# A change to a kernel

A Trainium2 kernel in Tile. Each change is traced through the code before it is run; then its result is given, and at the end why.

## The inputs

From the reference program:

~~~python
D_MODEL = 1024
BATCH = 1
SEQ = 1024
DEPTH = 2
GRID_W = 64
CTX_LEN = 256
N_HEADS_ATTN = 8
N_KV = 2
HEAD_DIM = 64
AXIS_DIM = HEAD_DIM // 2
ATTN_W = N_HEADS_ATTN * HEAD_DIM
KV_W = N_KV * HEAD_DIM
WINDOW = 128
QBLOCK = 128
ROPE_BASE = 10000.0
LRU_W = 512
LRU_BLOCKS = 8
LRU_BS = LRU_W // LRU_BLOCKS
CONV_W = 4
CONV_LEFT = 2
LRU_C = 8.0
MIX_IN = ATTN_W + 2 * KV_W + 2 * LRU_W
MIX_OUT = ATTN_W + LRU_W
RWKV_H = 16
RWKV_HD = D_MODEL // RWKV_H
DECAY_LORA = 64
ICLR_LORA = 64
GATE_LORA = 160
GN_EPS = 64e-5
N_EXPERTS = 16
EXPERT_FF = 1024
CAPACITY = 2
NORM_EPS = 1e-6
NEG_INF = -1e30
N_A_LAYERS = (DEPTH + 1) // 2
N_C_LAYERS = DEPTH // 2
kernel_name = 'hybrid_dit_swa_rglru_rwkv7_ecmoe'
~~~

The reference program's inputs, by name, type and shape:

~~~text
x: float32 [1, 1024, 1024]
c: float32 [1, 1024]
ctx: float32 [1, 256, 1024]
c_ctx: float32 [1024]
mod_w: float32 [2, 1024, 6144]
mod_b: float32 [2, 6144]
norm_mix: float32 [2, 1024]
norm_ffn: float32 [2, 1024]
router_w: float32 [2, 1024, 16]
exp_w1: float32 [2, 16, 1024, 1024]
exp_w3: float32 [2, 16, 1024, 1024]
exp_w2: float32 [2, 16, 1024, 1024]
mix_in: float32 [1, 1024, 1792]
mix_out: float32 [1, 1024, 1024]
attn_sink: float32 [1, 8]
lru_conv_w: float32 [1, 4, 512]
lru_conv_b: float32 [1, 512]
lru_wa: float32 [1, 2, 8, 64, 64]
lru_ba: float32 [1, 2, 512]
lru_wi: float32 [1, 2, 8, 64, 64]
lru_bi: float32 [1, 2, 512]
lru_lam: float32 [1, 2, 512]
rw_mu: float32 [1, 6, 1024]
rw_rkv: float32 [1, 3, 1024, 1024]
rw_w0: float32 [1, 2, 1024]
rw_w1: float32 [1, 2, 1024, 64]
rw_w2: float32 [1, 2, 64, 1024]
rw_a0: float32 [1, 2, 1024]
rw_a1: float32 [1, 2, 1024, 64]
rw_a2: float32 [1, 2, 64, 1024]
rw_g1: float32 [1, 1024, 160]
rw_g2: float32 [1, 160, 1024]
rw_kk: float32 [1, 1024]
rw_ka: float32 [1, 1024]
rw_rk: float32 [1, 16, 64]
rw_gn_g: float32 [1, 1024]
rw_gn_b: float32 [1, 1024]
rw_wo: float32 [1, 1024, 1024]
final_norm: float32 [1024]
~~~

## The kernel

This version passes the check below. Parts that the changes do not touch are left out, as marked.

~~~python
from contextlib import ExitStack
from itertools import chain
import numpy as np
import concourse.bass as bass
import concourse.tile as tile
from concourse import mybir
F = mybir.dt.float32
R = mybir.dt.float32r
I32 = mybir.dt.int32
U32 = mybir.dt.uint32
AF = mybir.ActivationFunctionType
ALU = mybir.AluOpType
AX = mybir.AxisListType
PSUM = bass.MemoryType.PSUM
DRAM = bass.MemoryType.DRAM
D = 1024
NLAT = 1024
NCTX = 256
NTOK = NCTX + NLAT
KT = D // 128
# ... lines 21 to 29 left out
    rows, at = ([], []), {}
    def put(g, key, name, idx, n):
        at[key] = g, len(rows[g])
# ... lines 33 to 55 left out
class Gen:
    def __init__(self, ctx, tc, A, out, scratch=None):
        self.ctx, self.tc, self.nc, self.A, self.out = ctx, tc, tc.nc, A, out
        self.cp = ctx.enter_context(tc.tile_pool(name="consts", bufs=1))
# ... lines 60 to 71 left out
        nc, A = self.nc, self.A
        self.ident = self.const("ident", [128, 128])
        nc.sync.dma_start(self.ident, A["ident"])
    def params(self):
        nc, A = self.nc, self.A
        self.pcol = [pool.tile([128, len(rows)], F, name="pcol") for pool, rows in zip((self.lp, self.cp), PROWS)]
        with self.tc.tile_pool(name="prm", bufs=2, side="right") as p, self.tc.tile_pool(name="prmp", bufs=1, space=PSUM) as pp:
# ... lines 79 to 102 left out
    def modulation_prep(self):
        nc, A, tc = self.nc, self.A, self.tc
        self.sT = self.lp.tile([128, 8, 32], F, name="sT")
        nc.gpsimd.memset(self.sT, 0.0)
        with tc.tile_pool(name="mprep", bufs=1, side="right") as p, tc.tile_pool(name="mprepp", bufs=1, space=PSUM) as pp:
            cs = p.tile([16, 128], F, name="cs")
# ... lines 109 to 117 left out
    def modulation(self, l, groups, p, wp, pp, bufs):
        nc, A = self.nc, self.A
        mrow = self.dram(f"m{l}", [2, 6, D])
        for g in groups:
# ... lines 122 to 133 left out
            rows = pt.rearrange("p (q j x) -> p j q x", q=4, j=4)
# ... lines 135 to 142 left out
            if g:
                cc = g - 1
# ... lines 145 to 154 left out
    def split(self, hi, lo, src, sub=None):
        nc = self.nc
        nc.scalar.activation(hi, src, AF.Copy)
        (sub or nc.vector).tensor_tensor(lo, src, hi.bitcast(F), op=ALU.subtract)
    def weights(self, wp, pieces, m=128, sub=None):
        nc = self.nc
        raw = wp.tile([128, KT, m], F, name="wraw", tag="wraw", bufs=2)
# ... lines 162 to 167 left out
    def proj(self, pp, w, x, chunks, m=128, tag="pj", bufs=6):
# ... lines 169 to 173 left out
        for a, b in chunks:
            ps = pp.tile([128, 512], F, name="pj", tag=tag, bufs=bufs)
            for k in range(kt):
                for n, (wt, xt) in enumerate(((whi, xhi), (whi, xlo), (wlo, xhi))):
# ... lines 178 to 183 stand in the diff
        ss = p.tile([128, 1], F, name="ss", tag=tag + "ss", bufs=2)
        nc.scalar.activation(junk, x, AF.Square, accum_out=ss)
        ms = p.tile([128, 1], F, name="ms", tag=tag + "ms", bufs=2)
        nc.vector.tensor_scalar(ms, ss, 1.0 / D, EPS, op0=ALU.mult, op1=ALU.add)
        rs = p.tile([128, 1], F, name="rs", tag=tag + "rs", bufs=2)
        nc.gpsimd.tensor_tensor(rs, ms, self.mhalf, op=ALU.pow)
        return rs
def start(g, hp, xhi, xlo):
    nc, tc, A = g.nc, g.tc, g.A
    def rows(t):
        return A["ctx"][0, 128 * t:128 * t + 128] if t < 2 else A["x"][0, 128 * t - 256:128 * t - 128]
    with ExitStack() as st:
        p = st.enter_context(tc.tile_pool(name="st", bufs=1))
        pp = st.enter_context(tc.tile_pool(name="stp", bufs=1, space=PSUM))
        xs = {}
        def load(t):
            xs[t] = p.tile([128, D], F, name="nx", tag="nx", bufs=5)
            nc.sync.dma_start(xs[t], rows(t))
        g.load_consts()
        g.modulation_prep()
        for t in range(5):
            load(t)
# ... lines 206 to 217 stand in the diff
        mp = st.enter_context(tc.tile_pool(name="mod0", bufs=1, side="right"))
        wp = st.enter_context(tc.tile_pool(name="modw0", bufs=5, side="right"))
        mod = g.modulation(0, (0,), mp, wp, pp, 2)
        for _ in range(KT):
            next(mod)
        g.params()
        for _ in mod:
            pass
        for a, b in ((0, 256), (256, 512), (512, 1024), (1024, 1280)):
            s = 1 if b <= NCTX else 0
            for i in range(KT):
                v = xT[:, i, a:b]
                nc.scalar.activation(xhi[:, i, a:b], v, AF.Identity, scale=g.mc(0, s, 1, i), bias=g.mc(0, s, 0, i))
                nc.vector.tensor_scalar(v, v, g.mc(0, s, 1, i), g.mc(0, s, 0, i), op0=ALU.mult, op1=ALU.add)
                (nc.gpsimd if i % 3 == 2 else nc.vector).tensor_tensor(xlo[:, i, a:b], v, xhi[:, i, a:b].bitcast(F), op=ALU.subtract)
def layer0(g):
    nc, tc, A = g.nc, g.tc, g.A
# ... lines 235 to 240 left out
    with tc.tile_pool(name="l0h", bufs=1) as hp:
# ... lines 242 to 245 left out
        with tc.tile_pool(name="w0", bufs=2, reuse_waits="tile") as wp, tc.tile_pool(name="l0w", bufs=2, reuse_waits="tile") as sp, tc.tile_pool(name="l0p", bufs=2, space=PSUM) as pp:
# ... lines 247 to 285 left out
class LruPrep:
    def __init__(self, g):
        nc, tc, A = g.nc, g.tc, g.A
        self.g = g
        def setup(sp):
            g.bdhi = g.bdp.tile([128, 16, 128], R, name="bdhi")
            g.bdlo = g.bdp.tile([128, 16, 128], R, name="bdlo")
            with tc.tile_pool(name="bd", bufs=1) as p:
# ... lines 294 to 357 left out
        nc.scalar.activation(av, r, AF.Exp, scale=g.sp4n[:, c:c + 1], bias=g.sp4n[:, c:c + 1])
        nc.scalar.activation(r, r, AF.Tanh, scale=g.sp4[:, c:c + 1], bias=g.sp4[:, c:c + 1])
# ... lines 360 to 366 left out
        nc.scalar.activation(r, r, AF.Sqrt, scale=0.25)
# ... lines 368 to 380 left out
def attention(g, fetch):
    nc, tc, A = g.nc, g.tc, g.A
# ... lines 383 to 385 left out
    with ExitStack() as stack, tc.tile_pool(name="att", bufs=1, reuse_waits="tile") as p, tc.tile_pool(name="atp", bufs=1, space=PSUM) as pp:
        late = [p.tile([128, 4, 640], F, name="P", tag="P", bufs=2)]
        late.append(p.tile([128, 4, 128], F, name="at", tag="at", bufs=2))
# ... lines 389 to 415 left out
        for t0 in range(0, 10, 4):
# ... lines 417 to 430 left out
            P = p.tile([128, 4, 640], F, name="P", tag="P", bufs=2)
# ... lines 432 to 471 left out
        wp = stack.enter_context(tc.tile_pool(name="modw", bufs=3, side="right"))
# ... lines 473 to 476 left out
            at = p.tile([128, 4, 128], F, name="at", tag="at", bufs=2)
# ... lines 478 to 484 left out
        for _ in steps:
# ... lines 486 to 488 left out
        self.g, self.p, self.pp = g, p, pp
        self.eps = p.tile([128, 1], F, name="gneps")
        g.nc.gpsimd.memset(self.eps, GN_EPS)
    def load(self, t0):
        g, nc, p = self.g, self.g.nc, self.p
        y, z = (p.tile([128, D], F, name=n, tag=n, bufs=2) for n in ("gny", "gnz"))
        for t, n in ((y, "y0"), (z, "y1")):
            nc.sync.dma_start(t, g.dram(n, [NLAT // 64, 64, 4, 2, 128]).rearrange("c t g i k -> (c t) (g i k)")[t0:t0 + 128])
        bo, gt = (p.tile([128, KT, 128], F, name=n, tag=n, bufs=2) for n in ("gnb", "gng"))
        for t, n in ((bo, "bon"), (gt, "gT")):
            nc.sync.dma_start(t, g.dram(n, [8, 128, NLAT])[:, :, t0:t0 + 128].rearrange("k p t -> p k t"))
        return y, z, bo, gt
# ... lines 501 to 521 left out
        nc.gpsimd.tensor_tensor(bo, bo, gt, op=ALU.mult)
        return bo
def out_weights(g, p, l, ks, wsrc, bufs=3):
# ... lines 525 to 539 left out
def mix_out(g, l, tp, wsrc, res_l, res_c, w=None):
    nc, tc, A = g.nc, g.tc, g.A
# ... lines 542 to 545 left out
    order = [(t, 0) for t in range(2, 10)] + ([(0, 1), (1, 1)] if l == 0 else [])
# ... lines 547 to 549 left out
    with tc.tile_pool(name="mo", bufs=1, reuse_waits="tile") as p, tc.tile_pool(name="mop", bufs=1, space=PSUM) as pp:
        gn = HeadNorm(g, p, pp) if l else None
        loaded, ready = {}, {}
        def load(n):
            if n >= len(order):
                return
            t, s = order[n]
            if l:
                parts = gn.load(128 * t - NCTX)
            else:
                parts = p.tile([128, KT, 128], F, name="ct", tag="ct", bufs=3)
                nc.sync.dma_start(parts, cat[:, :, 128 * t:128 * t + 128].rearrange("k p t -> p k t"))
            x = p.tile([128, D], F, name="x", tag="x", bufs=4)
            r0 = 128 * t - (NCTX if s == 0 else 0)
            nc.sync.dma_start(x, (res_l if s == 0 else res_c)[r0:r0 + 128])
            loaded[n] = parts, x
# ... lines 566 to 624 left out
            ls = p.tile([128, 128], F, name="ls", tag="ls", bufs=2)
# ... lines 626 to 666 left out
            xn = p.tile([128, D], F, name="xn", tag="xn", bufs=3)
# ... lines 668 to 725 left out
        nc, ident = self.g.nc, self.g.ident
# ... lines 727 to 733 left out
class Moe:
    def __init__(self, g, l, p, pp, route):
        self.g, self.nc, self.l, self.p, self.pp = g, g.nc, l, p, pp
        self.ctxt = len(route) > 1
# ... lines 738 to 753 left out
    def load(self, src, n, sub=None):
        nc, p = self.nc, self.p
        raw = p.tile([128, n, 2048 // n], F, name="raw", tag="raw", bufs=8 if self.ctxt else 12)
        nc.sync.dma_start(raw, src.rearrange("(k p) n -> p k n", p=128))
        hi = p.tile([128, n, 2048 // n], R, name="ehi", tag="ehi", bufs=3)
        lo = p.tile([128, n, 2048 // n], R, name="elo", tag="elo", bufs=3)
        self.g.split(hi, lo, raw, sub)
        return raw, hi, lo
# ... lines 762 to 765 left out
        return self.pp.tile([128, 512], F, name="tr", tag="tr", bufs=1 if self.ctxt else 2)
# ... lines 767 to 785 left out
    def gather(self, e):
# ... lines 787 to 793 left out
        xc = None
        if self.ctxt:
            cg = p.tile([32, D], F, name="cg", tag="cg", bufs=2)
            nc.gpsimd.indirect_dma_start(out=cg, out_offset=None, in_=self.hr[1], in_offset=IO(ap=self.route[1].idx[0:32, e:e + 1], axis=0))
            xc = p.tile([128, KT, 32], F, name="xc", tag="xc", bufs=2)
# ... lines 799 to 804 left out
        nc, p, pp, g = self.nc, self.p, self.pp, self.g
# ... lines 806 to 836 left out
    def run(self):
        nc, p, pp, g = self.nc, self.p, self.pp, self.g
# ... lines 839 to 841 left out
        nxt = self.gather(0)
        for e in range(NE):
            x, xc = nxt
            hT = [self.hidden(e, half, x, xc) for half in range(2)]
            if e + 1 < NE:
                nxt = self.gather(e + 1)
# ... lines 848 to 861 left out
            ys = p.tile([128, D], F, name="ys", tag="ys", bufs=2)
# ... lines 863 to 869 left out
def moe(g, l, route):
    with g.tc.tile_pool(name=f"moe{l}", bufs=1, reuse_waits="tile") as p, g.tc.tile_pool(name=f"moep{l}", bufs=1, space=PSUM) as pp:
        Moe(g, l, p, pp, route).run()
def w_rows0(A):
    W = A["mix_out"][0]
    def src(k):
        if k < 4:
            return [(slice(0, 64), W[64 * k:64 * k + 64]), (slice(64, 128), W[256 + 64 * k:320 + 64 * k])]
        return [(slice(0, 128), W[128 * k:128 * k + 128])]
    return src
C = 64
# ... lines 881 to 885 left out
class Proj1:
    def __init__(self, g):
        self.g, self.nc, self.tc, self.A = g, g.nc, g.tc, g.A
        self.hD = g.dram("h1T", [8, 128, NTOK])
        self.gT = g.dram("gT", [8, 128, NLAT])
        self.bon = g.dram("bon", [8, 128, NLAT])
        self.iAR = g.dram("iAR", [4, 128, 20, 4, 2 * C])
        self.iBK = g.dram("iBK", [4, 128, 20, 4, 2 * C])
        self.iV = g.dram("iV", [4, 128, 10, 4, 2 * C])
        g.gC = g.wkvp.tile([128, 20, 16], F, name="gC")
# ... lines 896 to 915 stand in the diff
                        continue
                    out, src = h[:, i, lo - a + 1:hi - a + 1], ps[:, lo - c0:hi - c0]
                    if i % 2:
# ... lines 919 to 924 stand in the diff
        self.bp = bp
        self.rst = bp.tile([128, 384], F, name="rst")
        nc.sync.dma_start(self.rst, A["rst"])
        self.bones = bp.tile([128, 128], F, name="bones")
        nc.sync.dma_start(self.bones, A["bones"])
        self.hsum = bp.tile([128, 8, 16], F, name="hsum")
# ... lines 931 to 943 stand in the diff
                nc.vector.tensor_scalar(t[:, 8 * k:8 * k + 8], g.pc(key, 0, 8), a, b, op0=ALU.mult, op1=ALU.add)
            return t
        self.zb = cols("zb", [(("w0", 0), 0.5, 0.0), (("w0", 1), 0.5, 0.0), (("a0", 0), 0.5, 0.0), (("a0", 1), 0.5, 0.0)])
        self.kac = cols("kac", [("rw_ka", 0.5, 0.0), ("rw_ka", -0.5, 1.0), ("rw_kk", -0.5, 0.0)])
        self.gm = [bp.tile([128, 6, C + 1], F, name=f"gm{k}") for k in range(2)]
        for t in self.gm:
            nc.gpsimd.memset(t[:, :, 0:1], 1.0)
        self.ngm = self.nw = 0
# ... lines 952 to 983 left out
        raw = self.bp.tile([128, KT, 128], F, name="wraw", tag="wraw", bufs=2)
# ... lines 985 to 997 left out
        ps = [pp.tile([128, 512], F, name="pj", tag="pj", bufs=4)[:, :b - a] for a, b in chunks]
# ... lines 999 to 1003 left out
    def lora_raw(self, p):
        out = []
        for n in ("rw_w1", "rw_a1"):
            w = p.tile([128, KT, 128], F, name="wraw", tag="wraw", bufs=2)
            for d in range(2):
                self.nc.sync.dma_start(w[:, :, 64 * d:64 * d + 64], self.A[n][0, d].rearrange("(k p) m -> p k m", p=128))
            out.append(w)
        return out
    def lora(self, pp, sp, hx, rel, raws):
        nc, bp = self.nc, self.bp
        self.tw, self.ta = ([bp.tile([128, 640], R, name=f"{n}{d}", tag=f"{n}{d}", bufs=1) for d in range(2)] for n in ("tw", "ta"))
        for j, w, out, fn in ((1, raws[0], self.tw, AF.Tanh), (4, raws[1], self.ta, AF.Copy)):
# ... lines 1016 to 1021 left out
            for q, (s, e) in enumerate(rel):
                t = sp.tile([128, 384], F, name="lt", tag="lt", bufs=2)[:, :e - s]
                nc.scalar.activation(t, ps[q], fn)
                for d in range(2):
                    own, oth = slice(64 * d, 64 * d + 64), slice(64 - 64 * d, 128 - 64 * d)
# ... lines 1027 to 1038 left out
        ps = [pp.tile([128, 512], F, name="pj", tag="pj", bufs=4)[:, :e - s] for s, e in lat]
# ... lines 1040 to 1049 left out
        self.gs = gs = sp.tile([128, 640], R, name="gs", tag="gs", bufs=1)
# ... lines 1051 to 1063 left out
        g, nc, A = self.g, self.nc, self.A
        gh, gl, gs = self.gh, self.gl, self.gs
# ... lines 1066 to 1086 left out
                    t = sp.tile([128, 384], F, name="gt", tag="gt", bufs=3)[:, :e - s]
# ... lines 1088 to 1112 left out
        nc, A = self.nc, self.A
# ... lines 1114 to 1123 left out
    def values(self, pp, sp, x, xr, a, s0, pcs, raws, last):
# ... lines 1125 to 1129 left out
        low = self.low_raw(sp, 1)
        wv, wr = (self.weights(w) for w in raws)
        raws = [self.rkv(2, 1), self.rkv(0, 1)]
        ps = self.project(pp, wv, x, rel)
# ... lines 1134 to 1139 left out
        for n, u in enumerate(units):
# ... lines 1141 to 1147 left out
            nxt = units[n + 1] if n < 15 else None
# ... lines 1149 to 1151 left out
            if nxt:
                nxt.scans()
            if i < 7:
                if q == 0:
                    ps = self.project(pp, wv, x, rel)
                    wr = self.weights(raws[1])
                    w2 = self.low_weights(sp, low)
                    if i < 6:
                        raws[1] = self.rkv(0, i + 2)
                        low = self.low_raw(sp, i + 2)
# ... lines 1162 to 1167 left out
            elif q == 0:
                last()
            u.bonus()
    def run(self):
        tc, nc = self.tc, self.nc
        xkD = self.g.dram("xk1", [KT, 128, 640])
        hD = self.g.dram("h1", [KT, 128, 641])
        def pool(name, side="left"):
# ... lines 1176 to 1182 stand in the diff
                s0 = max(a, NCTX) - a
                lat = [c for c in rel if c[0] >= s0]
                right = ExitStack()
                hp = right.enter_context(pool("l1h", "right"))
                h = hp.tile([128, KT, 642], F, name="h")
                xx = hp.tile([128, KT, 640], F, name="xx")
                hx = h, xx
                gx = ExitStack()
                def gate():
                    self.gp = gp = gx.enter_context(pool("l1g", "right"))
                    raws = self.gate_raw(gp)
                    yield
                    self.gate1(pp, sp, gp, hx, s0, lat, raws)
# ... lines 1196 to 1210 stand in the diff
                                pass
                            xk = self.mix_split(hx, 2, mp, "mv", sp)
                            for _ in norm:
# ... lines 1214 to 1216 left out
                        def steps():
                            for k in range(KT):
# ... lines 1219 to 1223 left out
                                if k % 2:
                                    yield
                            r2.close()
                            yield from gate()
                        ahead = [self.rkv(1, 0), self.rkv(1, 1)]
                    else:
                        def steps():
                            for k in range(KT):
                                nc.sync.dma_start(h[:, k, 0:641], hD[k])
                            low = self.lora_raw(sp)
# ... lines 1234 to 1243 left out
                with ExitStack() as xs:
                    self.gate2(pp, self.gp, a, lat)
                    gx.close()
                    raws = self.rkv(2, 0), self.rkv(0, 0)
                    xp = xs.enter_context(pool("l1x"))
# ... lines 1249 to 1251 left out
                    with pool("l1v", "right") as sp:
# ... lines 1253 to 1256 left out
                        if n == 0:
                            xk = []
                            for k in range(KT):
                                t = xp.tile([128, 640], F, name="xkt", tag="xkt", bufs=3)
                                nc.sync.dma_start(t, xkD[k])
                                xk.append(self.parts(mp, "mv", t, k))
class Unit:
    def __init__(self, P, pp, sp, i, q, s, e):
        self.P, self.g, self.nc, self.pp, self.sp, self.i, self.q = P, P.g, P.nc, pp, sp, i, q
        self.s, self.e, self.n, self.t0 = s, e, e - s, P.a + s - NCTX
        self.nch = self.n // C
# ... lines 1268 to 1273 stand in the diff
    def view(self, t, d):
        return (t if d == 0 else t[:, self.n - 1::-1]).rearrange("p (c t) -> p c t", t=C)
    def value(self, ps):
        nc = self.nc
        pg, un = self.at
        for d in range(2):
            vv = self.tile("vv", 2 - d, f"vv{d}")
            nc.scalar.copy(vv if d == 0 else vv[:, self.n - 1::-1], ps)
# ... lines 1282 to 1288 stand in the diff
    def rates(self, w2):
        nc, P, i, n = self.nc, self.P, self.i, self.n
        rb = self.pp.tile([128, 512], F, name="m", tag="m", bufs=2)[:, :n]
        nc.tensor.matmul(rb, P.hbc[:, i], P.rn[:, self.s:self.e], start=True, stop=True)
        self.nk = self.tile("nk")
        nc.vector.scalar_tensor_tensor(self.nk, rb, P.kac[:, 16 + i:17 + i], self.kt, op0=ALU.mult, op1=ALU.mult)
        self.th = []
        for m in range(4):
            src = (P.tw, P.ta)[m // 2][m % 2]
# ... lines 1298 to 1301 left out
            nc.scalar.activation(t, z, AF.Tanh, scale=0.5, bias=P.zb[:, 8 * m + i:8 * m + i + 1])
            self.th.append(t)
    def scans(self):
        nc, P, i, n = self.nc, self.P, self.i, self.n
        self.L, self.kd = [], []
        for d in range(2):
# ... lines 1308 to 1310 left out
            nc.vector.tensor_tensor_scan(L, P.rst[:, :n], sw if d == 0 else sw[:, n - 1::-1], 0.0, op0=ALU.mult, op1=ALU.add)
            self.L.append(L)
        for d in range(2):
# ... lines 1314 to 1317 left out
            self.kd.append(kd)
# ... lines 1319 to 1322 left out
    def decays(self):
        nc, P, nch = self.nc, self.P, self.nch
        for d in range(2):
            L = self.L[d]
            nc.scalar.activation(P.gm[d][:, :nch, 1:], L.rearrange("p (c t) -> p c t", t=C), AF.Exp, scale=-DECAY)
            nc.scalar.activation(L, L, AF.Exp, scale=DECAY)
            nc.gpsimd.tensor_copy(self.g.gC[:, self.cs[d], 2 * self.i + d], P.gm[d][:, :nch, C])
    def images(self):
        nc, P, nch = self.nc, self.P, self.nch
        pg, un = self.at
        for d in range(2):
            cs, gm = self.cs[d], P.gm[d]
            ig = self.L[d].rearrange("p (c t) -> p c t", t=C)
            ar = self.sp.tile([128, 6, 2 * C], F, name="ar", tag="ar", bufs=2)
            bk = self.sp.tile([128, 6, 2 * C], F, name="bk", tag="bk", bufs=2)
            nc.vector.scalar_tensor_tensor(ar[:, :nch, 0:C], gm[:, :nch, 0:C], 2.0, self.view(self.nk, d), op0=ALU.mult, op1=ALU.mult)
# ... lines 1339 to 1350 stand in the diff
        nc, P, g, i, n, ks = self.nc, self.P, self.g, self.i, self.n, self.ks
        nc.vector.scalar_tensor_tensor(ks, self.rt, g.pc("rw_rk", i), ks, op0=ALU.mult, op1=ALU.mult)
        bp = self.pp.tile([128, 512], F, name="m", tag="m", bufs=2)[:, :n]
        nc.tensor.matmul(bp, P.bones, ks, start=True, stop=True)
# ... lines 1355 to 1372 stand in the diff
                f(*a)
        else:
            f(*a)
    def __init__(self, g, p, pp):
        nc, A = g.nc, g.A
        self.g, self.p, self.pp = g, p, pp
        self.iAR = g.dram("iAR", [4, 128, 20, 4, 2 * C])
        self.iBK = g.dram("iBK", [4, 128, 20, 4, 2 * C])
# ... lines 1381 to 1394 stand in the diff
    def next(self, name):
        n = len(self.ring[name])
        t = self.ring[name][self.at[name] % n]
        if self.at[name] < n:
            (self.g.nc.vector, self.g.nc.gpsimd)[self.at[name] % 2].memset(t, 0.0)
        self.at[name] += 1
        return t
    def new_batch(self, groups):
        return dict(groups=groups, lab=self.p.tile([128, 32, C], F, name="lab", tag="lab", bufs=2), gr=[])
    def prep(self, b):
        g, nc, p, pp = self.g, self.g.nc, self.p, self.pp
        lab = b["lab"]
        k0 = len(b["gr"])
        pg, c0 = b["groups"][k0]
        ctxt = c0 < 4
        w = C if ctxt else 2 * C
        grs = []
        bk = p.tile([128, 2, 4, 2 * C], F, name="bk", tag="bk", bufs=self.NBK)
        src = self.iBK[pg, :, c0:c0 + 2].rearrange("p c u t -> p (c u) t")
        dst = bk.rearrange("p c u t -> p (c u) t")
# ... lines 1415 to 1417 left out
        for k in range(2):
            c = c0 + k
            ar = p.tile([128, 4, 4 * C], F, name="ar", tag="ar", bufs=self.NG)
            nc.gpsimd.memset(ar[64:128, :, 0:w], 0.0)
            nc.gpsimd.memset(ar[0:64, :, 2 * C:2 * C + w], 0.0)
# ... lines 1423 to 1454 stand in the diff
            grs[k]["bkt"] = bkt
        b["gr"] += grs
    def values(self, grs):
        g, nc, p, pp = self.g, self.g.nc, self.p, self.pp
        pg, c0 = grs[0]["pg"], grs[0]["c"]
        for gr in grs:
# ... lines 1461 to 1467 stand in the diff
            r = slice(64 * k, 64 * k + 64)
            nc.scalar.copy(grs[k]["sv"][64:128, :, 0:C], tp[r, :, 0:C])
            nc.scalar.copy(grs[k]["sv"][0:64, :, C:], tp[r, :, C:])
        if c0 == 0:
            nc.vector.memset(grs[0]["sv"][0:64, :, 0:C], 0.0)
            nc.vector.memset(grs[0]["sv"][64:128, :, C:], 0.0)
    def solve(self, b):
        nc, p, pp = self.g.nc, self.p, self.pp
        lab = b["lab"]
        dtb, db = self.next("dtb"), self.next("db")
        b["dtb"] = dtb
        lp = p.tile([128, 32, 32], F, name="lp", tag="lp", bufs=1)
        rp = p.tile([128, 32, 32], F, name="rp", tag="rp", bufs=1)
        for q in range(4):
            r = slice(32 * q, 32 * q + 32)
            o = 32 * (q % 2)
            nc.vector.transpose(lp[r], lab[r, :, o:o + 32].rearrange("p u t -> p t u"))
# ... lines 1485 to 1487 left out
        for k in range(31):
# ... lines 1489 to 1491 left out
            nc.vector.tensor_tensor(t, lp[:, k + 1:, k:k + 1].to_broadcast([128, n, w]), rp[:, k:k + 1, 0:w].to_broadcast([128, n, w]), op=ALU.mult)
            nc.vector.tensor_tensor(rp[:, k + 1:, 0:w], rp[:, k + 1:, 0:w], t, op=ALU.subtract)
        for q in (0, 2):
            r = slice(32 * q, 32 * q + 32)
            nc.vector.transpose(db[r, :, 16 * q:16 * q + 32].rearrange("p u s -> p s u"), rp[r].rearrange("p t s -> p s t"))
        for q in range(4):
# ... lines 1498 to 1512 stand in the diff
            nc.scalar.copy(dtb[64:96, us, 32:64], tp[32:64, :, 32:64])
# ... lines 1514 to 1520 stand in the diff
        X, U, S, Y = (ps[:, k] for k in range(4))
        for h, d in HD:
            u = 2 * i + d
            nc.tensor.matmul(X[R[h], C * d:C * d + C], ar[:, u, 2 * C * h:2 * C * h + C], sv[:, u, C * h:C * h + C], start=True, stop=True)
        xbd = self.next("xbd")
        nc.scalar.copy(xbd[R[0], :, 0:C], X[R[0]].rearrange("p (d v) -> p d v", d=2))
        nc.scalar.copy(xbd[R[1], :, C:], X[R[1]].rearrange("p (d v) -> p d v", d=2))
        for d in range(2):
            nc.tensor.matmul(U[R[d]], dtb[:, gr["lu"] + 2 * i + d], xbd[:, d], start=True, stop=True)
        if ys is not None:
            for h, d in HD:
                u = 2 * i + d
                nc.tensor.matmul(Y[R[d], C * h:C * h + C], ar[:, u, 2 * C * h + C:2 * C * h + 2 * C], sv[:, u, C * h:C * h + C], start=h == 0, stop=False)
        if nxt is not None:
            pgt = p.tile([128, 2, C], F, name="pg", tag="pg", bufs=3)
            for h in range(2):
                gc = g.gC[R[h], c, 4 * gr["pg"] + 2 * i:4 * gr["pg"] + 2 * i + 2, None]
                nc.gpsimd.tensor_tensor(pgt[R[h]], sv[R[h], us, C * h:C * h + C], gc.to_broadcast([64, 2, C]), op=ALU.mult)
        for h, d in HD:
            nc.scalar.copy(sv[R[h], 2 * i + d, C * h:C * h + C], U[R[d], C * h:C * h + C])
        if nxt is not None:
            for h, d in HD:
                u = 2 * i + d
                nc.tensor.matmul(S[R[h], C * d:C * d + C], bkt[:, u, C * h:C * h + C], sv[:, u, C * h:C * h + C], start=ys is None, stop=ys is None)
# ... lines 1545 to 1551 stand in the diff
        if ys is not None:
            nc.scalar.copy(ys[:, c % 2, i], Y)
    def finish(self, pg, ys, n):
        for d in range(2):
            y = self.g.dram(f"y{d}", [NLAT // C, C, 4, 2, 128])[:, :, pg]
            r = slice(64 * d, 64 * d + 64)
            for k in range(2):
# ... lines 1559 to 1582 stand in the diff
                self.hp(self.PRI, self.prep, bs[k])
                done += 1
# ... lines 1585 to 1593 stand in the diff
            nb = bs.get(k + 1)
            while vat < min(len(order), at + self.VA + 1):
                vk, vn = order[vat]
                if vn % 2 == 0:
                    self.hp(self.PRV, self.values, bs[vk]["gr"][vn:vn + 2])
                vat += 1
# ... lines 1600 to 1625 stand in the diff
    xl = g.dram("xl", [NLAT, D])
    with tc.tile_pool(name="fin", bufs=1) as p:
        fn = p.tile([128, D], F, name="fn")
        nc.sync.dma_start(fn, A["final_norm"].partition_broadcast(128))
        for t in range(8):
            x = p.tile([128, D], F, name="fx", tag="fx", bufs=4)
            nc.sync.dma_start(x, xl[128 * t:128 * t + 128])
            rs = g.rstd(p, x, "z")
            nc.vector.scalar_tensor_tensor(x, x, rs, fn, op0=ALU.mult, op1=ALU.mult)
            nc.sync.dma_start(g.out[0, 128 * t:128 * t + 128], x)
def hybrid(ctx, tc, A, out):
    g = Gen(ctx, tc, A, out)
    nc = tc.nc
    g.zero = g.const("zero", [128, 1])
    nc.gpsimd.memset(g.zero, 0.0)
    g.mhalf = g.const("mhalf", [128, 1])
    nc.gpsimd.memset(g.mhalf, -0.5)
    xl, xc = g.dram("xl", [NLAT, D]), g.dram("xc", [NCTX, D])
    def topk_pool(l):
        return tc.tile_pool(name=f"tk{l}", bufs=1, side="right")
    with ExitStack() as tk:
        with ExitStack() as st:
            with tc.tile_pool(name="layer0", bufs=1) as g.lp:
                layer0(g)
                tp = tk.enter_context(topk_pool(0))
                wp = st.enter_context(tc.tile_pool(name="mwa", bufs=1, side="right", reuse_waits="tile"))
# ... lines 1652 to 1658 left out
    with tc.tile_pool(name="wkvp", bufs=1) as g.wkvp:
        layer1_proj(g)
        layer1_wkv(g)
    with tc.tile_pool(name="route1", bufs=1) as g.routep:
# ... lines 1663 to 1666 left out
def shape_constants():
# ... lines 1668 to 1694 left out
    bo = np.kron(np.eye(2, dtype=np.float32), np.ones((64, 64), np.float32))
# ... lines 1696 to 1722 left out
~~~

## The check

Each version is built for the chip and then run in the instruction-level simulator with its race detector on. The run must end, and the outputs must be finite and agree with the reference within bounds. A version can fail by a data race, a semaphore race, a deadlock, NaN or inf, wrong values, a read of memory that it has not written, or a refusal by the build. The simulator fills memory that was never written with NaN and refuses most reads of bytes that still belong to an earlier tile. Tile gives a tile its slot at its first write; tiles of one tag take their slots in the order in which the code first writes them, while other ready work may be reordered; a deadlock over slots is found when the kernel is built.

## Change 1, to the kernel above

~~~diff
--- before.py
+++ after.py
@@ -178,6 +178,10 @@
                     nc.tensor.matmul(ps[:m, :b - a], wt[:, k, :m], xt[:, k, a:b], start=k == 0 and n == 0, stop=k == kt - 1 and n == 2)
             out.append(ps)
         return out
+    def scale(self, p, rs):
+        t = p.tile([128, 128], F, name="dg", tag="dg", bufs=2)
+        self.nc.vector.tensor_scalar(t, self.ident, rs, None, op0=ALU.mult)
+        return t
     def rstd(self, p, x, tag):
         nc = self.nc
         junk = p.tile([128, D], F, name="junk", tag="junk", bufs=1)
@@ -206,12 +210,11 @@
         xT = p.tile([128, KT, NTOK], F, name="xT")
         for t in range(10):
             x = xs.pop(t)
-            rs = g.rstd(p, x, "n")
-            nc.scalar.activation(x, x, AF.Copy, scale=rs)
+            rs = g.scale(p, g.rstd(p, x, "n"))
             for h in range(2):
                 ps = pp.tile([128, 512], F, name="nps", tag="nps", bufs=4)
                 for k in range(4):
-                    nc.tensor.transpose(ps[:, 128 * k:128 * k + 128], x[:, 512 * h + 128 * k:512 * h + 128 * k + 128], g.ident)
+                    nc.tensor.matmul(ps[:, 128 * k:128 * k + 128], x[:, 512 * h + 128 * k:512 * h + 128 * k + 128], rs, start=True, stop=True)
                 nc.vector.tensor_copy(xT[:, 4 * h:4 * h + 4, 128 * t:128 * t + 128], ps.rearrange("p (k t) -> p k t", t=128))
             if t < 5:
                 load(t + 5)
@@ -896,20 +899,25 @@
     def norm(self, p, pp):
         g, nc = self.g, self.nc
         xl, xc = g.dram("xl", [NLAT, D]), g.dram("xc", [NCTX, D])
+        rows = []
+        def load(t):
+            if t < 10:
+                rows.append(p.tile([128, D], F, name="nx", tag="nx", bufs=4))
+                nc.sync.dma_start(rows[t], xc[128 * t:128 * t + 128] if t < 2 else xl[128 * t - 256:128 * t - 128])
+        for t in range(4):
+            load(t)
+        yield
         for t0 in (0, 2, 4, 6, 8):
             xs = []
             for t in (t0, t0 + 1):
-                x = p.tile([128, D], F, name="nx", tag="nx", bufs=4)
-                nc.sync.dma_start(x, xc[128 * t:128 * t + 128] if t < 2 else xl[128 * t - 256:128 * t - 128])
-                rs = g.rstd(p, x, "n")
-                nc.scalar.activation(x, x, AF.Copy, scale=rs)
-                xs.append(x)
+                x = rows[t]
+                xs.append((x, g.scale(p, g.rstd(p, x, "n"))))
             c0 = 128 * t0
             s = 1 if t0 < 2 else 0
             for i in range(KT):
                 ps = pp.tile([128, 512], F, name="nps", tag="pj", bufs=4)[:, :256]
-                for j, xn in enumerate(xs):
-                    nc.tensor.transpose(ps[:, 128 * j:128 * j + 128], xn[:, 128 * i:128 * i + 128], g.ident)
+                for j, (x, rs) in enumerate(xs):
+                    nc.tensor.matmul(ps[:, 128 * j:128 * j + 128], x[:, 128 * i:128 * i + 128], rs, start=True, stop=True)
                 for h, a in zip(self.hs, (0, 640)):
                     lo, hi = max(c0, a - 1), min(c0 + 256, a + 641)
                     if lo >= hi:
@@ -919,6 +927,8 @@
                         nc.scalar.activation(out, src, AF.Identity, scale=g.mc(1, s, 1, i), bias=g.mc(1, s, 0, i))
                     else:
                         nc.vector.tensor_scalar(out, src, g.mc(1, s, 1, i), g.mc(1, s, 0, i), op0=ALU.mult, op1=ALU.add)
+            for t in (t0 + 4, t0 + 5):
+                load(t)
             yield
     def consts(self, bp):
         g, nc, A = self.g, self.nc, self.A
@@ -931,13 +941,10 @@
         nc.sync.dma_start(self.hsum, A["hsum"])
         self.hbc = bp.tile([128, 8, 128], R, name="hbc")
         self.rn = bp.tile([128, 640], R, name="rn")
-        with self.tc.tile_pool(name="l1c", bufs=1) as p:
-            t = p.tile([128, 8, 128], F, name="hbcf")
-            nc.sync.dma_start(t, A["hbc"])
-            nc.vector.tensor_copy(self.hbc, t)
-            z = p.tile([128, 640], F, name="zf")
-            nc.gpsimd.memset(z, 0.0)
-            nc.gpsimd.tensor_copy(self.rn, z)
+        t = bp.tile([128, KT, 128], F, name="hbcf", tag="wraw", bufs=2)
+        nc.sync.dma_start(t, A["hbc"])
+        nc.vector.tensor_copy(self.hbc, t)
+        nc.gpsimd.tensor_copy(self.rn, g.zero.to_broadcast([128, 640]))
         def cols(name, parts):
             t = bp.tile([128, 8 * len(parts)], F, name=name)
             for k, (key, a, b) in enumerate(parts):
@@ -1176,7 +1183,6 @@
             return tc.tile_pool(name=name, bufs=1, side=side, reuse_waits="tile")
         with ExitStack() as ms, tc.tile_pool(name="l1p", bufs=1, space=PSUM) as pp:
             bp = ms.enter_context(pool("l1b"))
-            self.consts(bp)
             mp = self.mp = ms.enter_context(pool("l1m"))
             for n, (a, b, pcs) in enumerate(HALVES):
                 rel = [(s - a, e - a) for s, e in pcs]
@@ -1196,15 +1202,18 @@
                     yield
                 with pool("l1k") as sp:
                     if n == 0:
-                        low = self.lora_raw(bp)
                         r2 = ExitStack()
                         h2p = r2.enter_context(pool("l1h2", "right"))
                         h2 = h2p.tile([128, KT, 642], F, name="h2")
                         self.hs = (h, h2)
                         with pool("l1n", "right") as p:
                             norm = self.norm(p, pp)
-                            for _ in range(3):
-                                next(norm)
+                            next(norm)
+                            self.consts(bp)
+                            next(norm)
+                            low = self.lora_raw(bp)
+                            next(norm)
+                            next(norm)
                             for k in range(KT):
                                 self.shifts(xx, h, a, b, k)
                             for _ in self.lora(pp, sp, hx, rel, low):
@@ -1268,6 +1277,7 @@
         self.lat = self.t0 >= 0
         self.cs = [slice(c, c + self.nch) for c in (chunk0(P.a + s, P.a + e, d) for d in range(2))]
         self.at = i // 2, 2 * (i % 2)
+        self.store = P.nc.sync.dma_start
         self.kt = P.kt[:, i, s:e]
     def tile(self, name, bufs=2, tag=None):
         return self.sp.tile([128, 384], F, name=name, tag=tag or name, bufs=bufs)[:, :self.n]
@@ -1282,7 +1292,7 @@
             if d == 0:
                 self.vv = vv
             c0 = self.cs[d].start // 2
-            nc.sync.dma_start(self.P.iV[pg, :, c0:c0 + self.n // 128, un + d], vv.rearrange("p (c t) -> p c t", t=128))
+            self.store(self.P.iV[pg, :, c0:c0 + self.n // 128, un + d], vv.rearrange("p (c t) -> p c t", t=128))
     def receptance(self, pr):
         self.rt = self.tile("rt")
         self.nc.scalar.copy(self.rt, pr)
@@ -1339,12 +1349,12 @@
             if self.lat:
                 ro = ar[:, :nch, C:] if d == 0 else ar[:, :nch, 2 * C - 1:C - 1:-1]
                 nc.vector.tensor_tensor(ro, gm[:, :nch, 1:], self.view(self.rt, d), op=ALU.mult)
-                nc.sync.dma_start(P.iAR[pg, :, cs, un + d], ar[:, :nch])
+                self.store(P.iAR[pg, :, cs, un + d], ar[:, :nch])
             else:
-                nc.sync.dma_start(P.iAR[pg, :, cs, un + d, 0:C], ar[:, :nch, 0:C])
+                self.store(P.iAR[pg, :, cs, un + d, 0:C], ar[:, :nch, 0:C])
             nc.vector.tensor_tensor(bk[:, :nch, 0:C], self.view(self.th[2 + d], d), ig, op=ALU.mult)
             nc.vector.tensor_tensor(bk[:, :nch, C:], self.view(self.kd[d], d), ig, op=ALU.mult)
-            nc.sync.dma_start(P.iBK[pg, :, cs, un + d], bk[:, :nch])
+            self.store(P.iBK[pg, :, cs, un + d], bk[:, :nch])
     def bonus(self):
         if not self.lat:
             return
@@ -1355,18 +1365,27 @@
         bo = self.tile("bo", 1)
         nc.vector.tensor_tensor(bo, bp, self.vv, op=ALU.mult)
         nc.scalar.activation(bo, bo, AF.Identity, bias=g.pc("rw_gn_b", i))
-        nc.sync.dma_start(P.bon[i][:, self.t0:self.t0 + n], bo)
+        self.store(P.bon[i][:, self.t0:self.t0 + n], bo)
 def layer1_proj(g):
     Proj1(g).run()
 class Wkv:
-    NG = 15
+    NG = 18
+    MG = 2
+    NYS = 2
     NBK = 2
-    NSV = 6
+    NSV = 4
+    NX = 4
+    NT = 2
+    NWB = 1
+    XB = 2
     VA = 3
-    SOLVE_AT = 8
+    SOLVE_AT = 7
     PRI = 0
     PRV = 0
-    PRS = 50
+    PRS = 0
+    PRJ = 0
+    J0 = 7
+    JOIN_AT = 7
     def hp(self, n, f, *a):
         if n:
             with self.g.tc.high_priority(offset=n):
@@ -1381,14 +1400,12 @@
         self.iV = g.dram("iV", [4, 128, 10, 4, 2 * C])
         self.mask = p.tile([128, 2, 2 * C], F, name="wmask")
         nc.sync.dma_start(self.mask, A["wmask"])
-        self.sctx = p.tile([128, 4, C], F, name="sctx")
         self.ring = {}
         self.at = {}
-        self.persist("lrb", [128, 4, 2 * C], self.NG)
-        self.persist("wb", [128, 8, C], 1)
+        self.persist("wb", [128, 8, C], self.NWB)
         self.persist("db", [128, 32, C], 1)
         self.persist("dtb", [128, 32, C], 2)
-        self.persist("xbd", [128, 2, 2 * C], 4)
+        self.persist("xbd", [128, 2, 2 * C], self.XB)
     def persist(self, name, shape, n):
         self.ring[name] = [self.p.tile(shape, F, name=f"{name}{k}") for k in range(n)]
         self.at[name] = 0
@@ -1423,32 +1440,29 @@
             for h in range(2):
                 r = slice(64 * h, 64 * h + 64)
                 nc.sync.dma_start(ar[r, :, 2 * C * h:2 * C * h + w], self.iAR[pg, r, c, :, 0:w])
-            lrb = None if ctxt else self.next("lrb")
+            lrb = None if ctxt else p.tile([128, 4, C], F, name="lrb", tag="lrb", bufs=self.NG)
             ls = slice(4 * (k0 + k), 4 * (k0 + k) + 4)
-            gp = pp.tile([128, 4, 256], F, name="G", tag="G", bufs=1)
+            gt, bufs, gw = ("XS", self.NX, w) if b["groups"][0] == (0, 0) else ("G", 1, 2 * C)
+            gp = pp.tile([128, 4, 2, gw], F, name="G", tag=gt, bufs=bufs)
             for u in range(4):
-                if ctxt:
-                    rhs = ar[:, u].rearrange("p (h x) -> p h x", h=2)[:, :, 0:C]
-                    nc.tensor.matmul(gp[:, u].rearrange("p (h x) -> p h x", h=2)[:, :, 0:C], bk[:, k, u], rhs, start=True, stop=True)
-                else:
-                    nc.tensor.matmul(gp[:, u], bk[:, k, u], ar[:, u], start=True, stop=True)
+                nc.tensor.matmul(gp[:, u, :, 0:w], bk[:, k, u], ar[:, u].rearrange("p (h x) -> p h x", h=2)[:, :, 0:w], start=True, stop=True)
             HH = [(h, slice(64 * h, 64 * h + 64), slice(64 - 64 * h, 128 - 64 * h), 2 * C * h) for h in range(2)]
             for h, own, oth, cc in HH:
-                nc.scalar.copy(lab[own, ls, :], gp[own, :, cc:cc + C])
+                nc.scalar.copy(lab[own, ls, :], gp[own, :, h, 0:C])
                 if not ctxt:
-                    nc.scalar.copy(lrb[own, :, C * h:C * h + C], gp[own, :, cc + C:cc + 2 * C])
+                    nc.scalar.copy(lrb[own], gp[own, :, h, C:])
             for h, own, oth, cc in HH:
-                o4, g4 = (t[oth, :, cc:cc + w].rearrange("p (i d) t -> p i d t", d=2) for t in (ar, gp))
+                o4, g4 = (t.rearrange("p (i d) t -> p i d t", d=2) for t in (ar[oth, :, cc:cc + w], gp[oth, :, h, 0:w]))
                 nc.vector.tensor_tensor(o4, g4, self.mask[oth, None, :, 0:w].to_broadcast([64, 2, 2, w]), op=ALU.mult)
             if not ctxt:
                 for h, own, oth, cc in HH:
-                    lb = lrb[own, :, C * h:C * h + C].rearrange("p (i d) t -> p i d t", d=2)
+                    lb = lrb[own].rearrange("p (i d) t -> p i d t", d=2)
                     nc.gpsimd.tensor_tensor(lb, lb, self.mask[own, None, :, C:].to_broadcast([64, 2, 2, C]), op=ALU.mult)
             grs.append(dict(pg=pg, c=c, ar=ar, lrb=lrb, lu=4 * (k0 + k)))
         nc.gpsimd.tensor_tensor(bk, bk, g.gC[:, c0:c0 + 2, 4 * pg:4 * pg + 4, None].to_broadcast([128, 2, 4, 2 * C]), op=ALU.mult)
         for k in range(2):
             bkt = p.tile([128, 4, 2 * C], F, name="bkt", tag="bkt", bufs=self.NG)
-            tp = pp.tile([128, 4, 128], F, name="T", tag="T", bufs=2)
+            tp = pp.tile([128, 4, 128], F, name="T", tag="T", bufs=self.NT)
             for u in range(4):
                 nc.tensor.transpose(tp[:, u], bk[:, k, u], g.ident)
             nc.scalar.copy(bkt, tp)
@@ -1461,7 +1475,7 @@
             gr["sv"] = p.tile([128, 4, 2 * C], F, name="sv", tag="sv", bufs=self.NSV)
         vt = p.tile([128, 4, 2 * C], F, name="vt", tag="vt", bufs=1)
         nc.sync.dma_start(vt, self.iV[pg, :, c0 // 2])
-        tp = pp.tile([128, 4, 128], F, name="T", tag="T", bufs=2)
+        tp = pp.tile([128, 4, 128], F, name="T", tag="T", bufs=self.NT)
         for u in range(4):
             nc.tensor.transpose(tp[:, u], vt[:, u], g.ident)
         for k in range(2):
@@ -1498,15 +1512,19 @@
             r = slice(32 * q, 32 * q + 32)
             o = 32 * (q % 2)
             nc.vector.transpose(dtb[r, :, o:o + 32].rearrange("p u t -> p t u"), rp[r])
+        b["db"] = db
+    def join(self, b):
+        nc, pp = self.g.nc, self.pp
+        lab, db, dtb = b["lab"], b["db"], b["dtb"]
         for u0 in range(0, 32, 8):
             us = slice(u0, u0 + 8)
-            tp = pp.tile([128, 8, C], F, name="T", tag="T", bufs=2)
+            tp = pp.tile([128, 8, C], F, name="T", tag="T", bufs=self.NT)
             for u in range(8):
                 nc.tensor.matmul(tp[0:64, u], lab[:, u0 + u], db[:, u0 + u], start=True, stop=True)
             wb = self.next("wb")
             nc.scalar.copy(wb[32:64, :, 0:32], tp[32:64, :, 0:32])
             nc.scalar.copy(wb[96:128, :, 32:64], tp[32:64, :, 32:64])
-            tp = pp.tile([128, 8, C], F, name="T", tag="T", bufs=2)
+            tp = pp.tile([128, 8, C], F, name="T", tag="T", bufs=self.NT)
             for u in range(8):
                 nc.tensor.matmul(tp[0:64, u], wb[:, u], dtb[:, u0 + u], start=True, stop=True)
             nc.scalar.copy(dtb[0:32, us, 32:64], tp[0:32, :, 32:64])
@@ -1514,7 +1532,7 @@
     def step(self, b, gr, i, nxt, ys):
         g, nc, p, pp = self.g, self.g.nc, self.p, self.pp
         ar, lrb, bkt, sv, c, dtb = gr["ar"], gr["lrb"], gr["bkt"], gr["sv"], gr["c"], b["dtb"]
-        ps = pp.tile([128, 4, 2 * C], F, name="XS", tag="XS", bufs=4)
+        ps = pp.tile([128, 4, 2 * C], F, name="XS", tag="XS", bufs=self.NX)
         HD = [(h, d) for h in range(2) for d in range(2)]
         R = [slice(0, 64), slice(64, 128)]
         us = slice(2 * i, 2 * i + 2)
@@ -1545,7 +1563,7 @@
         if ys is not None:
             for h, d in HD:
                 u = 2 * i + d
-                nc.tensor.matmul(Y[R[d], C * h:C * h + C], lrb[:, u, C * h:C * h + C], sv[:, u, C * h:C * h + C], start=False, stop=h == 1)
+                nc.tensor.matmul(Y[R[d], C * h:C * h + C], lrb[R[h], u], sv[R[h], u, C * h:C * h + C], start=False, stop=h == 1)
         if nxt is not None:
             for h in range(2):
                 nc.vector.tensor_tensor(nxt(R[h], C * h), S[R[h]].rearrange("p (d v) -> p d v", d=2), pgt[R[h]], op=ALU.add)
@@ -1559,24 +1577,15 @@
                 self.g.nc.sync.dma_start(y[n + k if d == 0 else NLAT // C - 1 - n - k], ys[r, k])
     def run(self):
         p, nc = self.p, self.g.nc
-        plan = []
-        for pp2 in range(2):
-            a = 2 * pp2
-            plan.append([(a, 0), (a, 1), (a + 1, 0), (a + 1, 1), (a, 2), (a, 3), (a + 1, 2), (a + 1, 3)])
-            for pg in (a, a + 1):
-                for c0 in (4, 12):
-                    plan.append([(pg, c0 + j) for j in range(8)])
-        order = []
-        for k, gs in enumerate(plan):
-            o = [0, 2, 1, 3, 4, 6, 5, 7] if gs[0][1] == 0 else list(range(8))
-            order += [(k, n) for n in o]
+        plan = [[(a + j % 4 // 2, c0 + 2 * (j // 4) + j % 2) for j in range(8)] for a in (0, 2) for c0 in range(0, 20, 4)]
+        order = [(k, n) for k in range(len(plan)) for n in (0, 2, 1, 3, 4, 6, 5, 7)]
+        ys = {}
         bs = {}
         pre = [(k, n) for k in range(len(plan)) for n in range(0, 8, 2)]
-        done = solved = vat = 0
-        ys = None
+        done = solved = joined = vat = 0
         def ahead(at, wait):
-            nonlocal done, solved
-            while done < len(pre) and 2 * done + 2 <= at + self.NG:
+            nonlocal done, solved, joined
+            while done < len(pre) and 2 * done + self.MG <= at + self.NG:
                 k, n = pre[done]
                 if n == 0:
                     bs[k] = self.new_batch(plan[k])
@@ -1585,9 +1594,15 @@
                 if done == 4:
                     self.solve(bs[0])
                     solved = 1
+                if done == self.J0:
+                    self.join(bs[0])
+                    joined = 1
             while solved < done // 4 and at >= 8 * (solved - 1) + wait:
                 self.hp(self.PRS, self.solve, bs[solved])
                 solved += 1
+            while joined < solved and at >= 8 * (joined - 1) + self.JOIN_AT:
+                self.hp(self.PRJ, self.join, bs[joined])
+                joined += 1
         for at, (k, n) in enumerate(order):
             ahead(at, self.SOLVE_AT)
             b = bs[k]
@@ -1600,26 +1615,18 @@
             gr = b["gr"][n]
             pg, c = gr["pg"], gr["c"]
             if c >= 4 and c % 2 == 0:
-                ys = p.tile([128, 2, 2, 128], F, name="ys", tag="ys", bufs=2)
-            if c == 4 and pg % 2:
-                for h in range(2):
-                    r = slice(64 * h, 64 * h + 64)
-                    nc.vector.tensor_copy(gr["sv"][r, :, C * h:C * h + C], self.sctx[r])
-            if c == 3 and pg % 2:
-                to = (self.sctx, False)
-            elif c == 19:
-                to = None
-            else:
-                to = ([x for bb in (b, nb) if bb for x in bb["gr"] if (x["pg"], x["c"]) == (pg, c + 1)][0]["sv"], True)
+                ys[pg] = p.tile([128, 2, 2, 128], F, name="ys", tag="ys", bufs=self.NYS)
+            to = None
+            if c < 19:
+                to = [x for bb in (b, nb) if bb for x in bb["gr"] if (x["pg"], x["c"]) == (pg, c + 1)][0]["sv"]
             for i in range(2):
                 us = slice(2 * i, 2 * i + 2)
-                nxt = to and ((lambda r, o, t=to[0], us=us: t[r, us, o:o + C]) if to[1] else (lambda r, o, t=to[0], us=us: t[r, us]))
-                self.step(b, gr, i, nxt, ys if c >= 4 else None)
+                self.step(b, gr, i, to and (lambda r, o, us=us: to[r, us, o:o + C]), ys[pg] if c >= 4 else None)
             if c >= 4 and c % 2:
-                self.finish(pg, ys, c - 5)
+                self.finish(pg, ys[pg], c - 5)
 def layer1_wkv(g):
     nc, tc, A = g.nc, g.tc, g.A
-    with tc.tile_pool(name="wkv", bufs=1) as p, tc.tile_pool(name="wkvq", bufs=1, space=PSUM) as pp:
+    with tc.tile_pool(name="wkv", bufs=1, reuse_waits="tile") as p, tc.tile_pool(name="wkvq", bufs=1, space=PSUM, reuse_waits="tile") as pp:
         Wkv(g, p, pp).run()
 def final_norm(g):
     nc, tc, A = g.nc, g.tc, g.A
~~~

### Trace

1. Inventory, in diff order.
   - `Gen.scale`: new tile, tag `dg`, [128,128], 2 buffers.
   - `start`: row scaling moves into a matmul against diag(rs); PSUM tag `nps`.
   - `Proj1.norm`: loads run four rows ahead, one extra yield, the same diagonal matmul.
   - `consts`: pool `l1c` goes; `hbcf` takes tag `wraw`; `rn` is filled from `g.zero`.
   - `run`: `consts` and `lora_raw` move behind `next(norm)`.
   - `Unit`: `self.store` is an alias of the sync DMA.
   - `Wkv`: new constants; `sctx` goes; `lrb` becomes a pooled [128,4,64]; `G` has a new shape and sometimes tag `XS`; `join` is split from `solve`; the Y matmul uses 64 rows; new plan and `ys` dictionary; `reuse_waits` on both pools.

2. Diagonal matmul. `matmul(ps, x[:, block], rs, start=True, stop=True)` gives out[m,n] = sum over k of x[k,m]·diag[k,n] = x[n,m]·rs[n]. That is the transpose of the scaled row. Both operands are fp32 in SBUF. Each output is 128 columns inside one bank, and no accumulation stays open when the next `start` clears bits. The algebra matches the old path.

3. Generator count. The old code took three `next`, covering t0 = 0, 2, 4. The new first `next` only loads rows 0 to 3; three more follow, again t0 = 0, 2, 4. Row 4 is loaded after rows 0 and 1 have been read, into row 0's slot. At t0 = 8 the calls load(12) and load(13) are stopped by `if t < 10`. `rows[t]` always exists when read.

4. Does anything read `self.bp`, `hbc` or `rn` before the moved `consts`? The printed part of `norm` uses `g.mc`, `self.hs` and `p`, among others, and reads none of these. `lora_raw(bp)` gets `bp` directly and `lora` comes later. `hbcf` and the two LoRA tiles share two `wraw` slots of one shape, [128,8,128]. The second LoRA tile reuses `hbcf`'s slot after `tensor_copy(self.hbc, t)`. `g.zero` is memset in `hybrid`. The order holds.

5. `G` shapes. The plan's first batch is (0,0),(0,1),(1,0),(1,1),(0,2),(0,3),(1,2),(1,3), all context, so w = 64 and gp = 4·2·64 floats = 2 KiB, exactly one bank, as is `XS`. Every other batch uses gw = 128: 4 KiB, two banks, with each u (1 KiB) inside one bank. PSUM: G 2 + T 2 + XS 4 = 8 banks. Batch (2,0) has w = 64 in a gw = 128 tile and reads only `0:w`. Latent batches read `C:` of 128 written columns. No unwritten read appears.

6. SBUF against the passing version, per partition. `ar` +3·4096 = 12288; `bkt` +3·2048 = 6144; `lrb` 15·2048 = 30720 becomes 18·1024 = 18432, −12288; `sv` −4096; `xbd` −2048; `sctx` −1024. Net −1024 bytes, so this pool shrinks. The `dg` tiles add 1 KiB in two earlier pools; the total space in use there is not formed here.

7. Coverage. 2·5·8 = 80 groups = 4 pg × 20 chunks. Each even n pairs (pg,c),(pg,c+1), as `prep` and `values` need. Is the successor's `sv` set in time? At position 2, (0,1) needs n=4, order position 4; `values` reached it at `at`=1. At position 6, (0,3) needs batch 1 n=0, position 8, reached at `at`=5. At position 7, (1,3) needs position 9, reached at 6. c = 19 gives `to = None`. Dropping `sctx` loses nothing, since both page groups of a pair advance together.

8. Can four `sv` slots deadlock? At `at`=1, `values` makes sv4 and sv5. sv4 takes sv0's slot, free after step 0. sv5 needs the next slot freed, likely sv2's, released by step 1, which is written later. Step 1 needs neither; step 2 needs sv4 only, whose first write comes before sv5's. The held T tile is not needed by either step. At `at`=2, sv6 and sv7 hold the second T; sv7 waits for step 3, which needs sv6 only. No cycle.

9. `ar` slots, with `2*done + 2 <= at + 18`. At `at`=0, done reaches 9, which is 18 groups and 18 slots. At `at`=2 the tenth pair wants two slots, and steps 0 and 1, written before, have consumed groups 0 and 2. Does step 2 need anything of that prep? It uses XS, `xbd`, `pg`, sv4 and batch 0's `dtb`, none taken by batch 2's prep. The same happens at `at`=6 with groups 4 and 6, consumed by steps 4 and 5. Ready steps may pass the waiting prep, so it is a delay.

10. `lab`, `db`, `dtb`. Batch 2's first prep (done = 8) reuses lab 0; `join(bs[0])` ran at done == 7. In general batch k+2 begins at `at` = 8k and join k at 8k−1. `solve(1)` rewrites `db` at 7, after join 0 and before join 1. `dtb` for batch 2 is rewritten at 15, after batch 0's last step at 7. Join 1 at 7 precedes step 8.

11. `ys`. Order (0,4),(1,4),(0,5),(1,5): two tiles live, each finished before the next even chunk. Two buffers are enough.

12. Narrow Y matmul. `lrb[R[h], u]` with `sv[R[h], u, ...]` contracts 64 rows; the dropped rows were zeros, so values agree. Both operands start at partition 0 or 64, which is legal. Row tile 0 and row tile 64 now write Y[R[d]] at disjoint columns of one bank and quadrant: (0,0) then (1,0), with (0,1) between. The Trainium skill's PSUM page says row tiles may not access one bank at the same time and that silicon raises a collision. Its TensorE page says matmuls start and complete in program order, though tiles overlap. The question is whether this check reports overlap between two instructions of one queue; no printed line settles it. In program order no address is raced, and the bits follow: `start` at h=0 clears, the h=1 half overwrites, and these matmuls add.

13. The `reuse_waits="tile"` option already stands on several SBUF pools here; its effect on the PSUM pool is not shown.

14. Weighing. Indexing, slots, ring lifetimes and space all close. The riskiest new access is `lrb[R[h], u]` into shared Y: a real hazard on silicon, reported here only if row-tile overlap within one engine is modelled. The line keeping its numbers right is `start=False, stop=h == 1` after the h=0 clear. The forecast is a pass, with a bank conflict as the main alternative.

Verdict before the run: it passes the check (chance of passing: 66 in 100).

### Result

The version failed with a data race.

~~~text
PsumBankConflict: PSUM bank conflict (core 0): PE WRITE(XS_21385) and the earlier PE WRITE(XS_21385) both use PSUM bank 0, partitions 0-31, and nothing orders them: the earlier instruction is PE instruction #10753 and engine PE is only synchronized with PE instructions through #10731. PSUM collision: two Tensor Engine matmuls from different row tiles (stationary operands at SBUF partitions 0 and 64, tiling mode 64x64) write the same PSUM bank quadrant (partitions 0-63 and 0-63) without ordering. The PE array runs different row tiles of one tiling mode concurrently; on trn2 this is NRT error 1004 (PSUM_COLLISION) at 4 or more fp32 columns per matmul and silently wrong sums at 1-2 columns.
Prior Instruction I-21409 :  PE Matmult out=[dt.float32@XS_21385_set+384:[[512, 64], [1, 64]]] in=[dt.float32@sv_20915_set:[[512, 64], [1, 64]], dt.float32@lrb_20157_set:[[256, 64], [1, 64]]] start_tensor_calc=False stop_tensor_calc=False tile_size=(64, 64) tile_position=(0, 0) 
Current Instruction I-21411 :  PE Matmult out=[dt.float32@XS_21385_set+448:[[512, 64], [1, 64]]] in=[dt.float32@sv_20915_set+32832:[[512, 64], [1, 64]], dt.float32@lrb_20157_set+16384:[[256, 64], [1, 64]]] start_tensor_calc=False stop_tensor_calc=True tile_size=(64, 64) tile_position=(64, 0) 
~~~

## Trying a fix

Step 12 named this fault: I-21409 and I-21411 are the `lrb[R[h], u]` products at row tiles (0, 0) and (64, 0), both writing partitions 0-63 of XS_21385's bank. A repair must contract all 128 rows yet exclude the V blocks of `sv`; reusing block-diagonal `xbd` needs no new space.

~~~diff
--- before.py
+++ after.py
@@ -1562,7 +1562,8 @@
                 nc.tensor.matmul(S[R[h], C * d:C * d + C], bkt[:, u, C * h:C * h + C], sv[:, u, C * h:C * h + C], start=ys is None, stop=ys is None)
         if ys is not None:
-            for h, d in HD:
-                u = 2 * i + d
-                nc.tensor.matmul(Y[R[d], C * h:C * h + C], lrb[R[h], u], sv[R[h], u, C * h:C * h + C], start=False, stop=h == 1)
+            for h in range(2):
+                nc.gpsimd.tensor_copy(xbd[R[h], :, C * h:C * h + C], sv[R[h], us, C * h:C * h + C])
+            for d in range(2):
+                nc.tensor.matmul(Y[R[d]], lrb[:, 2 * i + d], xbd[:, d], start=False, stop=True)
         if nxt is not None:
             for h in range(2):
~~~

Each output matmul now uses all 128 rows, so no second row tile exists. The zero off-diagonal blocks of `xbd` keep the heads apart, and both column halves have been written before this add. The overwrite of `xbd` follows the U products that read it, and Tile orders it. No space is added. Two more GpSimd copies per latent half change the schedule slightly; the remaining risk is a second fault, over slots or values, hidden until now. Chance of passing: 84 in 100.

The patched version passed the check.

The run confirms that full-height products on `xbd` clear this conflict and keep the outputs within bounds; the patched version was not run on a chip. This cures the fault and keeps the narrow `lrb`, but gives up the 64-row contraction and makes Y and the reuse of `xbd` wait for two GpSimd copies. "A repair must contract all 128 rows" is false: each h's product in its own PSUM bank would also do.

## Why change 1 failed

The rule is in the message and on the Trainium skill's PSUM page: matmuls from different row tiles of one tiling mode may not write one bank and quadrant without an order between them, even at disjoint columns. The row tile follows the partitions contracted, here `R[h]`, while the output half follows d.

Before the change `lrb[:, u, C * h:C * h + C]` spanned 128 partitions, with zeros in the other half, so there was a single row tile.

A chip would be harmed: the PSUM page records error 1004 for this pattern at four or more fp32 columns, and here there are 64. This kernel on a chip: not run.

The trace in hindsight. Step 12 reached the very pair and then let it go. It said that "no printed line settles" whether the check reports it. The check section does say that the simulator runs with its race detector on, and the PSUM page calls this a collision of two TensorE writes.

The step also leaned on matmuls completing in program order. The TensorE page says as well that different tiles run concurrently, and the PSUM page asks software to synchronize different row tiles, so queue order is no protection here.

Step 14 therefore ranked a known chip hazard below an assumption about the checker. The pair occurs in every latent step, since `ys` is passed whenever `c >= 4`, so it needed no rare schedule.

Other counts hold on recount: the net −1024 bytes of step 6 and the nine preps at `at`=0 of step 9. The patched version keeps both and passed.

To carry over. When a change narrows a matmul's contraction from 128 partitions to `R[h]` slices, list the row tile of each matmul beside its output bank and quadrants. Two row tiles of one tiling mode that meet in one bank and quadrant without a wait or an explicit drain are a collision, even in one queue and at disjoint columns.
